# A change to a kernel

A Trainium2 kernel in raw Bass. Each change is traced through the code before it is run; then its result is given, and at the end why.

## The inputs

From the reference program:

~~~python
D_MODEL = 1024
BATCH = 1
SEQ = 256
DEPTH = 2
HEAD_DIM = 64
EPS = 1e-6
A_HEADS = 4
A_PATTERNS = ((128, 1), (512, 4), (2048, 16))
A_BLOCK = 128
ROPE_THETA = 500000.0
ROPE_DIM = HEAD_DIM // 4
R_HEADS = 4
R_QK_DIM = 64
R_V_DIM = 128
R_CHUNK = 128
R_ROPE_THETA = 10000.0
S_CHANNELS = 256
S_GROUP = 16
S_GROUPS = S_CHANNELS // S_GROUP
S_STATE = 64
A_WIDTH = A_HEADS * HEAD_DIM
R_WIDTH = R_HEADS * R_V_DIM
MIX_WIDTH = A_WIDTH + R_WIDTH + S_CHANNELS
IN_SPLITS = (A_WIDTH, A_WIDTH, A_WIDTH, R_HEADS * R_QK_DIM, R_HEADS * R_QK_DIM, R_WIDTH, R_WIDTH, S_CHANNELS)
IN_COLS = sum(IN_SPLITS)
D_FF = 2816
N_EXPERTS = 8
TOP_K = 2
D_FF_EXPERT = 3584
kernel_name = "hybrid_dilated_retention_s5_moe_block"
_drawn_inputs = setup_inputs
def setup_inputs(seed: int = 0) -> dict:
    key = jax.random.key(seed)
    ks = iter(jax.random.split(key, 32))
    f32 = jnp.float32
    L = DEPTH
    NE = (DEPTH + 1) // 2
    NO = DEPTH // 2
    G, P = S_GROUPS, S_STATE
    def nrm(shape, scale):
        return jax.random.normal(next(ks), shape, f32) * scale
    return {
        "x": nrm((BATCH, SEQ, D_MODEL), 1.0),
        "norm1_g": 1.0 + nrm((L, D_MODEL), 0.02),
        "w_in": nrm((L, D_MODEL, IN_COLS), D_MODEL ** -0.5),
        "q_norm_g": 1.0 + nrm((L, HEAD_DIM), 0.02),
        "k_norm_g": 1.0 + nrm((L, HEAD_DIM), 0.02),
        "ret_gn_g": 1.0 + nrm((L, R_WIDTH), 0.02),
        "ssm_a_re": -0.5 + nrm((L, G, P), 0.01),
        "ssm_a_im": jnp.pi * jnp.arange(P, dtype=f32)[None, None, :] + nrm((L, G, P), 0.01),
        "ssm_b_re": nrm((L, G, P, S_GROUP), (2 * S_GROUP) ** -0.5),
        "ssm_b_im": nrm((L, G, P, S_GROUP), (2 * S_GROUP) ** -0.5),
        "ssm_c_re": nrm((L, G, S_GROUP, P), 0.5),
        "ssm_c_im": nrm((L, G, S_GROUP, P), 0.5),
        "ssm_d": nrm((L, S_CHANNELS), 0.5),
        "ssm_log_dt": jax.random.uniform(next(ks), (L, G), f32, math.log(1e-3), math.log(1e-1)),
        "ssm_glu_w": nrm((L, S_CHANNELS, S_CHANNELS), S_CHANNELS ** -0.5),
        "ssm_glu_b": nrm((L, S_CHANNELS), 0.01),
        "w_out": nrm((L, MIX_WIDTH, D_MODEL), MIX_WIDTH ** -0.5),
        "norm2_g": 1.0 + nrm((L, D_MODEL), 0.02),
        "ffn_w_gate": nrm((NE, D_MODEL, D_FF), D_MODEL ** -0.5),
        "ffn_w_up": nrm((NE, D_MODEL, D_FF), D_MODEL ** -0.5),
        "ffn_w_down": nrm((NE, D_FF, D_MODEL), D_FF ** -0.5),
        "moe_router": nrm((NO, D_MODEL, N_EXPERTS), D_MODEL ** -0.5),
        "moe_w_gate": nrm((NO, N_EXPERTS, D_MODEL, D_FF_EXPERT), D_MODEL ** -0.5),
        "moe_w_up": nrm((NO, N_EXPERTS, D_MODEL, D_FF_EXPERT), D_MODEL ** -0.5),
        "moe_w_down": nrm((NO, N_EXPERTS, D_FF_EXPERT, D_MODEL), D_FF_EXPERT ** -0.5),
    }
def setup_inputs(seed=0):
    import zlib
    import numpy as np
    out = dict(_drawn_inputs(seed))
    spreads = {}
    factors = {'q_norm_g': 8.0, 'k_norm_g': 8.0, 'ssm_a_re': 39.228, 'ssm_glu_b': 22.123}
    for name, (base, spread) in spreads.items():
        noise = np.random.default_rng([zlib.crc32(name.encode()), seed]).standard_normal(out[name].shape)
        drawn = base * np.exp(spread * noise) if base else spread * noise
        out[name] = jnp.asarray(drawn.astype(out[name].dtype))
    for name, factor in factors.items():
        out[name] = (out[name] * factor).astype(out[name].dtype)
    return out
~~~

## The kernel

This version passes the check below. Parts that the changes do not touch are left out, as marked.

~~~python
from contextlib import ExitStack
import numpy as np
# ... lines 3 to 8 stand in the diff
AX_X = mybir.AxisListType.X
P = 128
SEQ, D = 256, 1024
NT = SEQ // P
KC = D // P
HD = 64
HEADS = 4
RV = 128
GROUPS, GC, STATES = 16, 16, 64
CH = 8
NCH = SEQ // CH
EPS = 1e-6
BLK = 512
PROJ = 2304
NE = 8
# ... lines 24 to 31 left out
NCONST = _at
# ... lines 33 to 39 left out
NPAR = _at
def constants():
# ... lines 42 to 53 left out
    for nm, theta, rot in (("A", 500000.0, 16), ("R", 10000.0, 64)):
        half = rot // 2
# ... lines 56 to 68 left out
    put("decay", np.stack([np.concatenate([dT[h, 0:P, :], dT[h, P:, P:]], 1) for h in range(HEADS)], 1))
    put("sg", np.stack([np.where(p < 64, -1, 1), np.where(p < 64, 1, -1)], 1))
    put("rev", np.tile(np.arange(NE, 0, -1), (P, 1)))
# ... lines 72 to 79 left out
    return mixer(0), mixer(1)
def trunk(nc, a, out):
    x, w_in, w_out = a["x"], a["w_in"], a["w_out"]
    w_gate, w_up, w_down = a["ffn_w_gate"], a["ffn_w_up"], a["ffn_w_down"]
    m_gate, m_up, m_down = a["moe_w_gate"], a["moe_w_up"], a["moe_w_down"]
    FU = w_gate.shape[2] // 256
    MU = m_gate.shape[3] // BLK
# ... lines 87 to 94 stand in the diff
    BASE = [0, MIX + FFN_TILES]
    gu_at = lambda u: MIX + 2 if u == 0 else MIX + 3 * u + 1
    d_at = lambda u: MIX + 3 * u + (5 if u < FU - 1 else 3)
    mgu_at = lambda u: 4 if u == 0 else 6 * u + 2
    md_at = lambda u: 6 * u + (10 if u < MU - 1 else 6)
    with ExitStack() as ctx:
        def sem(name):
            return ctx.enter_context(nc.semaphore(name))
# ... lines 103 to 187 stand in the diff
            v = cst[:, o:o + n]
            if len(shape) > 1:
                names = "abcd"[:len(shape)]
                v = v.rearrange(f"p ({' '.join(names)}) -> p {' '.join(names)}",
                                **{k: s for k, s in zip(names, shape)})
            return v
        def R(l, name, *shape):
            o, n = PO[name]
            v = par[:, l, o:o + n]
            if len(shape) > 1:
                names = "abcd"[:len(shape)]
                v = v.rearrange(f"p ({' '.join(names)}) -> p {' '.join(names)}",
                                **{k: s for k, s in zip(names, shape)})
            return v
        ident = C("ident")
        x_in, cst_in, par_in, router_in = sem("x_in"), sem("cst_in"), sem("par_in"), sem("router_in")
        tile_in = [sem(f"tile_in{s}") for s in range(RA)]
        tile_used = sem("tile_used")
        mtile_in = [sem(f"mtile_in{s}") for s in range(RM)]
        mtile_used = sem("mtile_used")
        ss_ready, rstd_ready, xs_ready = sem("ss_ready"), sem("rstd_ready"), sem("xs_ready")
        nT_ps, xnT_ready = sem("nT_ps"), sem("xnT_ready")
        proj_ready, u_ready = sem("proj_ready"), sem("u_ready")
        u_out, u_in = sem("u_out"), sem("u_in")
        sincos_arg, trig_ready, poles_ready, prep_ready = (
            sem("sincos_arg"), sem("trig_ready"), sem("poles_ready"), sem("prep_ready"))
        prepT_ps, prepT_ev, K_raw, K_ready, toep_in = (
            sem("prepT_ps"), sem("prepT_ev"), sem("K_raw"), sem("K_ready"), sem("toep_in"))
        x_ps, x_sb, scan_ready, hs_ready, y_ps = (
            sem("x_ps"), sem("x_sb"), sem("scan_ready"), sem("hs_ready"), sem("y_ps"))
        perm_ps, gelu_ready, y_out, z_in = sem("perm_ps"), sem("gelu_ready"), sem("y_out"), sem("z_in")
        glu_ps, sgm_ready, mixS_ready = sem("glu_ps"), sem("sgm_ready"), sem("mixS_ready")
        sq_ready, ssq_ready, rq_ready = sem("sq_ready"), sem("ssq_ready"), sem("rq_ready")
        qk_ready, qr_ready, qkT_ps, qkT_ready = sem("qk_ready"), sem("qr_ready"), sem("qkT_ps"), sem("qkT_ready")
        s_ps, s_masked, negm_ready, exp_ready, p_ready = (
            sem("s_ps"), sem("s_masked"), sem("negm_ready"), sem("exp_ready"), sem("p_ready"))
        pT_ps, PT_ready, att_ps = sem("pT_ps"), sem("PT_ready"), sem("att_ps")
        rs_ps, AT_ready, ry_ps = sem("rs_ps"), sem("AT_ready"), sem("ry_ps")
        var_ready, rvar_ready, mixed_ready = sem("var_ready"), sem("rvar_ready"), sem("mixed_ready")
        mT_ps, mixT_ready, h1_ready = sem("mT_ps"), sem("mixT_ready"), sem("h1_ready")
        sil_ready, hT_ready, h2_ready = sem("sil_ready"), sem("hT_ready"), sem("h2_ready")
        lg_ps, lgm_ready, lge_ready, mask_ready, pos_ps, hot_ready, flag_ready = (
# ... lines 230 to 238 stand in the diff
        block = ctx.enter_context(nc.Block())
        class Steps:
            def __init__(self, eng, s):
                self.eng, self.s, self.n = eng, s, 0
            def add(self, ins):
                ins.then_inc(self.s, 1)
                self.n += 1
# ... lines 246 to 251 left out
        def _(sp):
            sp.dma_start(h[:, :, :], x[0].rearrange("(t p) d -> p t d", p=P)).then_inc(x_in, 16)
            sp.dma_start(cst, a["consts"]).then_inc(cst_in, 16)
            sp.dma_start(par[:, :, :], a["params"]).then_inc(par_in, 16)
            sp.dma_start(router, a["router"]).then_inc(router_in, 16)
            def tile(k, dst_shape, src):
                if k >= RA:
                    sp.wait_ge(tile_used, k - RA + 1)
                v = ringA[k % RA].rearrange("p (c n) -> p c n", c=dst_shape)
                sp.dma_start(v, src).then_inc(tile_in[k % RA], 16)
# ... lines 262 to 272 left out
            k0 = MIX
            tile(k0, KC, rows(w_gate[0], 0, KC, 0, 256))
            tile(k0 + 1, KC, rows(w_up[0], 0, KC, 0, 256))
            with sp.Fori(0, PAIRS) as i:
                for j in range(2):
                    for m, w in ((0, w_gate), (1, w_up), (2, w_down)):
                        kk = k0 + 2 + 3 * j + m
                        sp.wait_ge(tile_used, i * 6 + (kk - RA + 1))
# ... lines 281 to 285 left out
                        sp.dma_start(v, src).then_inc(tile_in[kk % RA], 16)
            tile(k0 + FFN_TILES - 1, 2, w_down[0].rearrange("(u c p) n -> u p c n", c=2, p=P)[FU - 1])
            mixer_tiles(1)
            def mtile(m, e):
                if m < 4:
                    kind, u, half = "gu"[m // 2], 0, m % 2
                elif m >= ET - 2:
                    kind, u, half = "d", MU - 1, m % 2
                else:
                    r = (m - 4) % 6
                    u = (m - 4) // 6 + 1
                    kind, half = "gud"[r // 2], r % 2
                    if kind == "d":
                        u -= 1
                if kind == "d":
                    r0 = (4 * u + 2 * half) * P
# ... lines 302 to 304 left out
                return 4, w[0][e, half * 4 * P:(half + 1) * 4 * P, u * BLK:(u + 1) * BLK].rearrange(
                    "(c p) n -> p c n", p=P)
            def mload(m, e):
                c, src = mtile(m, e)
                sp.dma_start(ringM[m % RM].rearrange("p (c n) -> p c n", c=c), src).then_inc(mtile_in[m % RM], 16)
            def expert_pass(ps):
                used0 = ps * NE * ET
                for m in range(RM):
                    if ps == 0 and m < RA:
                        last = max(k for k in range(BASE[1] + MIX) if k % RA == m)
                        sp.wait_ge(tile_used, last + 1)
# ... lines 316 to 330 stand in the diff
            more = sp.value_load(flag[0:1, 0:1], min_val=0, max_val=1)
            with sp.If(more > 0):
                expert_pass(1)
            sp.wait_ge(out_ready, 1)
            sp.dma_start(out[0].rearrange("(t p) d -> p t d", p=P), h[:, :, :]).then_inc(out_done, 16)
            sp.wait_ge(out_done, 16)
        def s5_setup(l, eng, lk):
            def tt(o, x0, x1, op):
                lk.add(eng.tensor_tensor(o, x0, x1, op))
            def ts(o, x0, s1, s2=None, o0=ALU.mult, o1=None):
                lk.add(eng.tensor_scalar(o, x0, s1, s2, o0, o1) if o1 is not None
                       else eng.tensor_scalar(o, x0, s1, None, o0))
            sg, sg2 = C("sg")[:, 0:1], C("sg")[:, 1:2]
            S = lambda n: pv[:, n, :]
            mag, sn, cs, rden = S(0), S(1), S(2), S(3)
            nr, f1, f2, f3, f4, fre, fim, fs, fns = (S(n) for n in range(9, 18))
            are, aim = R(l, "are"), R(l, "aim")
# ... lines 348 to 425 left out
        def _(pool):
# ... lines 427 to 512 left out
        def _(act):
# ... lines 514 to 535 left out
            def blk(l, b):
                idx = {4: 0, 0: 1, 1: 2, 2: 3, 3: 4}[b]
                act.wait_ge(tile_used, BASE[l] + 2 * (idx + 1))
                for t in range(NT):
                    bank = {4: 4, 0: 0, 1: 2, 2: 4, 3: 0}[b] + t
                    if b == 4:
                        s.activation(proj[:, t, 2048:2304], PB[bank][:, 0:256], ACT.Silu).then_inc(proj_ready, 1)
                    elif b == 3:
                        s.activation(proj[:, t, 1536:1792], PB[bank][:, 0:256], ACT.Copy).then_inc(proj_ready, 1)
                        s.activation(proj[:, t, 1792:2048], PB[bank][:, 256:512], ACT.Silu).then_inc(proj_ready, 1)
                    else:
                        s.activation(proj[:, t, b * BLK:(b + 1) * BLK], PB[bank], ACT.Copy).then_inc(proj_ready, 1)
            norm(0)
            trig(0)
            for l in range(2):
# ... lines 551 to 557 left out
                s.activation(xs[:, :, 0:512], proj[:, :, 0:512], ACT.Square).then_inc(sq_ready, 1)
                blk(l, 1)
                for q in range(4):
                    act.wait_ge(prepT_ps, 8 * l + q + 1)
                    s.activation(Wl[:, 4 * q:4 * q + 4, :].rearrange("p a b -> p (a b)"), PB[6 + q % 2],
                                 ACT.Copy).then_inc(prepT_ev, 1)
                for q in range(4):
                    act.wait_ge(prepT_ps, 8 * l + 4 + q + 1)
                    s.activation(Kall[0:GC, 4 * q:4 * q + 4, :, :].rearrange("p g a b -> p (g a b)"),
                                 PB[6 + q % 2][0:GC, :], ACT.Copy).then_inc(K_raw, 1)
                blk(l, 2)
                for q in range(2):
                    act.wait_ge(qkT_ps, 4 * l + q + 1)
                    s.activation(qkT[:, 2 * q:2 * q + 2, :].rearrange("p a b -> p (a b)"), PB[2 + q],
                                 ACT.Copy).then_inc(qkT_ready, 1)
                blk(l, 3)
                for t in range(NT):
                    for hh in range(HEADS):
# ... lines 576 to 578 left out
                        s.activation(E[:, hh, c0:c1], E[:, hh, c0:c1], ACT.Exp,
                                     bias=st[:, 88 + 4 * t + hh:89 + 4 * t + hh]).then_inc(exp_ready, 1)
                for q in range(2):
                    act.wait_ge(qkT_ps, 4 * l + 2 + q + 1)
                    s.activation(qkT[:, 4 + 2 * q:6 + 2 * q, :].rearrange("p a b -> p (a b)"), PB[4 + q],
                                 ACT.Copy).then_inc(qkT_ready, 1)
                act.wait_ge(y_ps, l + 1)
                s.activation(G.rearrange("p a b -> p (a b)"), PB[7], ACT.Gelu_apprx_tanh).then_inc(gelu_ready, 1)
                for hh in range(HEADS):
                    act.wait_ge(pT_ps, 4 * l + hh + 1)
                    s.activation(PT[:, hh, :], PB[2 + hh % 2][:, 0:384], ACT.Copy).then_inc(PT_ready, 1)
                for j in range(2):
                    act.wait_ge(glu_ps, l + 1)
                    s.activation(sgm[:, j, :, :].rearrange("p a b -> p (a b)"), PB[6][:, 256 * j:256 * j + 256],
                                 ACT.Sigmoid, bias=R(l, "glub")[:, j:j + 1]).then_inc(sgm_ready, 1)
                for c in range(6):
                    act.wait_ge(mT_ps, 3 * l + c // 2 + 1)
                    src = PB[c // 2][:, 256 * (c % 2):256 * (c % 2) + 256]
                    if c < 2:
                        s.activation(xnT[:, c, :], src, ACT.Copy).then_inc(mixT_ready, 1)
                    else:
                        s.activation(xnT[:, c, :], src, ACT.Copy,
                                     scale=R(l, "gn")[:, c - 2:c - 1]).then_inc(mixT_ready, 1)
                act.wait_ge(h1_ready, 4 * (l + 1))
                norm(2 * l + 1)
                if l == 0:
                    trig(1)
                    def silu(used, p):
                        act.wait_ge(tile_used, used)
                        s.activation(fsil[p], PB[p], ACT.Silu).then_inc(sil_ready, 1)
                    silu(gu_at(0), 0)
                    silu(gu_at(1), 1)
                    with act.Fori(0, PAIRS - 1) as i:
                        for j in range(2):
                            act.wait_ge(hT_ready, i * 2 + (j + 1))
                            silu(i * 6 + gu_at(j + 2), j)
                    act.wait_ge(hT_ready, FU - 2)
                    silu(gu_at(FU - 1), 0)
# ... lines 617 to 652 stand in the diff
            with act.If(more > 0):
                expert_pass(1)
        @block.vector
        def _(dve):
            lk = Steps(dve, dve_step)
            v = nc.vector
            dve.wait_ge(par_in, 16)
# ... lines 660 to 663 left out
            for l in range(2):
                PR = 12 * l
                for f in range(2):
# ... lines 667 to 669 left out
                    v.tensor_copy(uTr[:, f, :, :].rearrange("p s k -> p k s"),
                                  PB[6 + f][:, 0:256].rearrange("p (k s) -> p k s", s=CH)).then_inc(u_ready, 1)
# ... lines 672 to 685 left out
                def rope(col, half, cos, sin, tmp, done, val):
                    n = 8 * half
                    for t in range(NT):
# ... lines 689 to 700 left out
                        v.tensor_tensor(x1, q[0], q[1], ALU.subtract).then_inc(done, 1)
                        v.tensor_tensor(x2, q[2], q[3], ALU.add).then_inc(done, 1)
                        dve.wait_ge(done, val + 2 * t + 2)
# ... lines 704 to 707 left out
                v.tensor_copy(flat(xsb), PB[6]).then_inc(x_sb, 1)
# ... lines 709 to 714 left out
                if l:
                    dve.wait_ge(y_out, 16 * CH * l)
                v.tensor_tensor_scan(flat(G), flat(mg), flat(t1), 0.0, ALU.mult, ALU.add).then_inc(scan_ready, 1)
# ... lines 718 to 725 left out
                v.tensor_tensor(Hs[:, :, 1:NCH + 1], t1, t2, ALU.subtract).then_inc(hs_ready, 1)
                for hh in range(HEADS):
                    dve.wait_ge(s_ps, 4 * l + hh + 1)
                    if hh == 0:
                        dve.wait_ge(toep_in, 16 * CH * (l + 1))
# ... lines 731 to 796 left out
                if l == 0:
                    def product(val, p):
                        dve.wait_ge(sil_ready, val)
                        v.tensor_tensor(fhT[p].rearrange("p a b -> p (a b)"), fsil[p], PB[2 + p],
                                        ALU.mult).then_inc(hT_ready, 1)
# ... lines 802 to 823 left out
            v.tensor_tensor(lg, PB[4][:, 0:16].rearrange("p (t e) -> p t e", t=NT), e8(S2(0)),
                            ALU.subtract).then_inc(lgm_ready, 1)
# ... lines 826 to 857 left out
            v.tensor_scalar(flag[:, 0:1], S2(11)[:, 0:1], float(P), None, ALU.is_gt).then_inc(flag_ready, 1)
            v.memset(PH[:, :, NE, :], 0.0).then_inc(first_y, 1)
            def expert_pass(ps):
                if ps:
                    lk.link(v.tensor_scalar(slot, slot, -float(P), None, ALU.add))
                for e in range(NE):
                    for t in range(NT):
                        v.tensor_scalar(PH[:, t, e, :], C("iota"), slot[:, t, e:e + 1], None,
                                        ALU.is_equal).then_inc(hot_ready, 1)
                        v.tensor_scalar(PG[:, t, e, :], C("iota"), slot[:, t, e:e + 1], gate[:, t, e:e + 1],
                                        ALU.is_equal, ALU.mult).then_inc(hot_ready, 1)
# ... lines 869 to 908 stand in the diff
            with dve.If(more > 0):
                expert_pass(1)
            v.memset(rt[:, 0:16], 0.0).then_inc(out_ready, 1)
        @block.tensor
        def _(pe):
            m = nc.tensor.matmul
            tr = nc.tensor.transpose
            pe.wait_ge(cst_in, 16)
            def norm_turn(n):
                for q in range(4):
                    for c in range(2):
                        for t in range(NT):
                            if q == 0 and c == 0:
                                pe.wait_ge(xs_ready, NT * n + t + 1)
                            kc = 2 * q + c
                            last = tr(PB[q][:, 256 * c + 128 * t:256 * c + 128 * t + 128],
                                      xs[:, t, kc * P:(kc + 1) * P], ident)
                    last.then_inc(nT_ps, 1)
            def arrived(k):
                pe.wait_ge(tile_in[k % RA], 16 * (k // RA + 1))
            def block_of(l, b, idx):
                b0 = {4: 4, 0: 0, 1: 2, 2: 4, 3: 0}[b]
                for kh in range(2):
# ... lines 932 to 934 left out
                    for c in range(4):
                        kc = 4 * kh + c
                        if idx == 0:
                            pe.wait_ge(xnT_ready, KC * 2 * l + kc + 1)
# ... lines 939 to 950 left out
            for l in range(2):
# ... lines 952 to 975 left out
                pe.wait_ge(u_in, 16 * CH * (l + 1))
# ... lines 977 to 1088 left out
                if l == 0:
# ... lines 1090 to 1092 left out
                    def gate_up(kk, i, p, first):
                        for which in range(2):
                            w = turns_in(kk + which, i).rearrange("p (c n) -> p c n", c=KC)
                            for j in range(2):
                                for kc in range(KC):
                                    if first and which == 0 and j == 0:
                                        pe.wait_ge(xnT_ready, KC + max(kc + 1, 2))
                                    last = m(PB[2 * which + p][:, 256 * j:256 * j + 256],
                                             w[:, kc, P * j:P * (j + 1)], xnT[:, kc, :],
                                             start=kc == 0, stop=kc == KC - 1)
                            last.then_inc(tile_used, 1)
                    def down(kk, i, p, first, final):
                        w = turns_in(kk, i).rearrange("p (c n) -> p c n", c=2)
                        for j in range(2):
                            for t in range(NT):
                                for n in range(2):
                                    last = m(PB[4 + 2 * n + t], fhT[p][:, j, t * P:(t + 1) * P],
                                             w[:, j, n * BLK:(n + 1) * BLK], start=first and j == 0,
                                             stop=final and j == 1, skip_group_check=True)
                        last.then_inc(tile_used, 1)
# ... lines 1113 to 1129 left out
            for t in range(NT):
                for kc in range(KC):
                    if t == 0:
                        pe.wait_ge(xnT_ready, 3 * KC + kc + 1)
# ... lines 1134 to 1143 left out
            def expert_pass(ps):
                G0 = (NE + 1) * ps
                def gather(e):
                    for half in range(2):
                        for c in range(4):
                            kc = 4 * half + c
                            for t in range(NT):
                                hot = (PH[:, t, e, :] if isinstance(e, int)
                                       else PH[:, t, bass.ds(e, 1), :].rearrange("p a b -> p (a b)"))
                                last = m(PB[1 + 2 * half][:, 128 * c:128 * c + 128], xs[:, t, kc * P:(kc + 1) * P],
                                         hot, start=t == 0, stop=t == NT - 1)
                        last.then_inc(xg_ps, 1)
                def scatter(q):
                    t, n = q // 2, q % 2
                    m(PB[7], PTcur[:, t * P:(t + 1) * P], yb[:, n * BLK:(n + 1) * BLK],
                      start=True, stop=True).then_inc(sc_ps, 1)
                pe.wait_ge(first_y, 1)
                pe.wait_ge(hot_ready, 32 * ps + 4)
                gather(0)
                pe.wait_ge(hot_ready, 32 * ps + 32)
                for e in range(NE):
                    for t in range(NT):
                        c0 = 256 * (e % 2) + 128 * t
                        last = tr(PB[4 + e // 2][:, c0:c0 + 128], PG[:, t, e, :], ident)
                    if e % 2:
                        last.then_inc(gT_ps, 1)
                pe.wait_ge(PTg_ready, 4 * (ps + 1))
# ... lines 1171 to 1192 stand in the diff
                            last = tr(PB[6][:, 128 * k:128 * k + 128], mh[:, u % 2, 128 * k:128 * k + 128], ident)
# ... lines 1194 to 1221 stand in the diff
                    down(MU - 1)
                pe.wait_ge(yA_ready, NE + G0 + 1)
                pe.wait_ge(yD_ready, 2 * (NE + G0 + 1))
                for q in range(4):
                    if q:
# ... lines 1227 to 1234 stand in the diff
            with pe.If(more > 0):
                expert_pass(1)
_WEIGHTS = ["x", "w_in", "w_out", "ffn_w_gate", "ffn_w_up", "ffn_w_down", "moe_w_gate", "moe_w_up", "moe_w_down"]
def small_params(i):
    def cols(v):
        return v.reshape(-1, P).T
    def both(a, b):
# ... lines 1242 to 1245 left out
    for l in range(2):
        br, bi = (i[n][l].transpose(1, 0, 2).reshape(STATES, -1) for n in ("ssm_b_re", "ssm_b_im"))
        cr, ci = (i[n][l].transpose(2, 0, 1).reshape(STATES, -1) for n in ("ssm_c_re", "ssm_c_im"))
        skip = np.zeros((P, GROUPS, GC), np.float32)
        for c in range(GC):
            skip[c, :, c] = i["ssm_d"][l].reshape(GROUPS, GC)[:, c]
# ... lines 1252 to 1258 left out
    return np.ascontiguousarray(np.stack(layers, 1), dtype=np.float32)
# ... lines 1260 to 1274 left out
~~~

## The check

Each version is built for the chip and then run in the instruction-level simulator with its race detector on. The run must end, and the outputs must be finite and agree with the reference within bounds. A version can fail by a data race, a semaphore race, a deadlock, NaN or inf, wrong values, a read of memory that it has not written, or a refusal by the build. The simulator fills memory that was never written with NaN and refuses most reads of bytes that still belong to an earlier tile.

## Change 1, to the kernel above

~~~diff
--- before.py
+++ after.py
@@ -3,6 +3,7 @@
 import concourse.bass as bass
 from concourse import mybir
 F32 = mybir.dt.float32
+F32R = mybir.dt.float32r
 I32 = mybir.dt.int32
 ALU = mybir.AluOpType
 ACT = mybir.ActivationFunctionType
@@ -87,8 +88,9 @@
     assert FU % 2 == 1 and MU % 2 == 1 and FU >= 3 and MU >= 5
     PAIRS = (FU - 1) // 2
     ET = 6 * MU
-    RA, RM = 6, 14
-    assert ET % RM == 0
+    RA, RM = 6, 7
+    RS = 3
+    assert ET % RM == 0 and ET % RS == 0
     ER = ET // RM
     MIX = 14
     FFN_TILES = 3 * FU
@@ -103,85 +105,84 @@
         psum = ctx.enter_context(nc.psum_tensor("psum", [P, 8, BLK], F32))
         PB = [psum[:, b, :] for b in range(8)]
         top = [0]
-        ARENA = 52800
-        arena = ctx.enter_context(nc.sbuf_tensor("arena", [P, ARENA], F32))
-        flag = ctx.enter_context(nc.sbuf_tensor("flag", [P, 2], I32))
+        ARENA = 53152
+        base = -(-nc.sbuf_base // 64) * 64
+        flag = nc.alloc_sbuf_tensor_at("flag", [P, 2], I32, offset=base + 4 * ARENA)
         scr_u = nc.dram_tensor("scratch_u", [256, 256], F32, kind="Internal").ap()
         scr_y = nc.dram_tensor("scratch_y", [256, 256], F32, kind="Internal").ap()
-        def take(*shape, at=None):
+        def take(name, *shape, at=None, dtype=F32):
             n = int(np.prod(shape))
-            o = top[0] if at is None else at
             if at is None:
-                top[0] += n
-            assert o + n <= ARENA, (o + n, ARENA)
-            v = arena[:, o:o + n]
-            names = "abcd"[:len(shape)]
-            if len(shape) > 1:
-                v = v.rearrange(f"p ({' '.join(names)}) -> p {' '.join(names)}",
-                                **{k: s for k, s in zip(names, shape)})
-            return v
-        h = take(NT, D)
-        cst = take(NCONST)
-        par = take(2, NPAR)
-        router = take(KC, NE)
-        xs = take(NT, D)
-        xnT = take(KC, SEQ)
-        st = take(256)
+                at = top[0]
+                top[0] += -(-n // 8) * 8
+            assert at + n <= ARENA, (name, at + n, ARENA)
+            t = nc.alloc_sbuf_tensor_at(name, [P, *shape], dtype, offset=base + 4 * at)
+            return t[tuple(slice(None) for _ in range(len(shape) + 1))]
+        def take_r(name, *shape):
+            return take(name, *shape, dtype=F32R)
+        h = take("h", NT, D)
+        cst = take("cst", NCONST)
+        par = take("par", 2, NPAR)
+        router = take("router", KC, NE)
+        xs = take("xs", NT, D)
+        xnT = take("xnT", KC, SEQ)
+        st = take("st", 256)
         ringA_at = top[0]
-        ringA = [take(2048) for _ in range(RA)]
+        ringA = [take(f"ringA{k}", 2048) for k in range(RA)]
         mix_at = top[0]
-        proj = take(NT, PROJ)
+        proj = take("proj", NT, PROJ)
         qk_at = top[0]
-        qkT = take(8, SEQ)
-        take(256)
-        vt = take(GROUPS, CH + 1, GC, at=qk_at)
-        wt = take(GROUPS, CH, GC, at=qk_at)
+        qkT = take("qkT", 8, SEQ)
+        top[0] += 256
+        vt = take("vt", GROUPS, CH + 1, GC, at=qk_at)
+        wt = take("wt", GROUPS, CH, GC, at=qk_at)
         E_at = top[0]
-        E = take(HEADS, 384)
-        PT = take(HEADS, 384)
-        AT = take(HEADS, 384)
-        Wpre = take(GROUPS, CH, GC, at=E_at)
-        Kall = take(GROUPS, CH, GC, at=E_at + 2048)
-        uTr = take(2, CH, NCH)
-        U = take(GROUPS, NCH)
-        xsb = take(GROUPS, NCH)
-        t1 = take(GROUPS, NCH)
-        t2 = take(GROUPS, NCH)
-        G = take(GROUPS, NCH)
-        Hs = take(GROUPS, NCH + 1)
-        zT = take(2, CH, NCH)
-        sgm = take(2, CH, NCH)
-        cosT = take(GROUPS, NCH)
-        sinT = take(GROUPS, NCH)
-        mg = take(GROUPS, NCH)
-        Mt = take(GROUPS, CH, GC)
-        Wl = take(GROUPS, P)
-        V = take(GROUPS, CH + 1, GC)
-        Tre = take(32, CH + 1)
-        Tim = take(32, CH + 1)
-        ptmp = take(4, 256)
-        pv = take(24, GROUPS)
-        prs = take(GROUPS, CH + 1)
-        tims = take(GROUPS, CH)
-        Bb1 = take(GROUPS, GC)
-        Bb2 = take(GROUPS, GC)
+        E = take("E", HEADS, 384)
+        PT = take("PT", HEADS, 384)
+        AT = take("AT", HEADS, 384)
+        Wpre = take("Wpre", GROUPS, CH, GC, at=E_at)
+        Kall = take("Kall", GROUPS, CH, GC, at=E_at + 2048)
+        uTr = take("uTr", 2, CH, NCH)
+        U = take("U", GROUPS, NCH)
+        xsb = take("xsb", GROUPS, NCH)
+        t1 = take("t1", GROUPS, NCH)
+        t2 = take("t2", GROUPS, NCH)
+        G = take("G", GROUPS, NCH)
+        Hs = take("Hs", GROUPS, NCH + 1)
+        zT = take("zT", 2, CH, NCH)
+        sgm = take("sgm", 2, CH, NCH)
+        cosT = take("cosT", GROUPS, NCH)
+        sinT = take("sinT", GROUPS, NCH)
+        mg = take("mg", GROUPS, NCH)
+        Mt = take("Mt", GROUPS, CH, GC)
+        Wl = take("Wl", GROUPS, P)
+        V = take("V", GROUPS, CH + 1, GC)
+        Tre = take("Tre", 32, CH + 1)
+        Tim = take("Tim", 32, CH + 1)
+        ptmp = take("ptmp", 4, 256)
+        pv = take("pv", 24, GROUPS)
+        prs = take("prs", GROUPS, CH + 1)
+        tims = take("tims", GROUPS, CH)
+        Bb1 = take("Bb1", GROUPS, GC)
+        Bb2 = take("Bb2", GROUPS, GC)
         rtA = xs[:, 1, 512:1024].rearrange("p (a b) -> p a b", a=4)
-        fsil = [take(BLK, at=mix_at + 512 * i) for i in range(2)]
-        fhT = [take(2, SEQ, at=mix_at + 1024 + 512 * i) for i in range(2)]
+        fsil = [take(f"fsil{i}", BLK, at=mix_at + 512 * i) for i in range(2)]
+        fhT = [take(f"fhT{i}", 2, SEQ, at=mix_at + 1024 + 512 * i) for i in range(2)]
         moe_at = mix_at + (RM - RA) * 2048
-        ringM = ringA + [take(2048, at=mix_at + 2048 * i) for i in range(RM - RA)]
-        top[0] = moe_at
-        xgT = take(KC, P)
-        PH = take(NT, NE + 1, P)
+        ringM = ringA + [take(f"ringM{i}", 2048, at=mix_at + 2048 * i) for i in range(RM - RA)]
+        top[0] = -(-moe_at // 16) * 16
+        whi, wlo = take_r("whi", RS, 2048), take_r("wlo", RS, 2048)
+        xgh, xgl = take_r("xgh", KC, P), take_r("xgl", KC, P)
+        mhh, mhl = take_r("mhh", 2, 4, P), take_r("mhl", 2, 4, P)
+        PH = take("PH", NT, NE + 1, P)
         PG_at = top[0]
-        PG = take(NT, NE, P)
-        PTg = take(NE, SEQ)
-        PTcur = take(SEQ)
-        msil = [take(BLK, at=PG_at + BLK * i) for i in range(2)]
-        mh = take(2, BLK, at=PG_at + 2 * BLK)
-        mhT = take(2, 4, P)
-        yb = take(D)
-        rt = take(320)
+        PG = take("PG", NT, NE, P)
+        PTg = take("PTg", NE, SEQ)
+        PTcur = take("PTcur", SEQ)
+        msil = [take(f"msil{i}", BLK, at=PG_at + BLK * i) for i in range(2)]
+        mh = take("mh", 2, BLK, at=PG_at + 2 * BLK)
+        yb = take("yb", D)
+        rt = take("rt", 320)
         assert top[0] <= ARENA, top[0]
         def C(name, *shape):
             o, n = CO[name]
@@ -230,9 +231,10 @@
             sem("lg_ps"), sem("lgm_ready"), sem("lge_ready"), sem("mask_ready"), sem("pos_ps"),
             sem("hot_ready"), sem("flag_ready"))
         gT_ps, PTg_ready, first_y = sem("gT_ps"), sem("PTg_ready"), sem("first_y")
-        xg_ps, xgA_ready, xgD_ready = sem("xg_ps"), sem("xgA_ready"), sem("xgD_ready")
-        msil_ready, mh_ready, mhT_ps, mhT_ready = (
-            sem("msil_ready"), sem("mh_ready"), sem("mhT_ps"), sem("mhT_ready"))
+        xg_ps, xgh_ready, xgl_ready = sem("xg_ps"), sem("xgh_ready"), sem("xgl_ready")
+        whi_ready, wlo_ready = sem("whi_ready"), sem("wlo_ready")
+        msil_ready, mh_ready, mhT_ps, mhh_ready, mhl_ready = (
+            sem("msil_ready"), sem("mh_ready"), sem("mhT_ps"), sem("mhh_ready"), sem("mhl_ready"))
         yA_ready, yD_ready, sc_ps, sc_done, out_ready, out_done = (
             sem("yA_ready"), sem("yD_ready"), sem("sc_ps"), sem("sc_done"), sem("out_ready"), sem("out_done"))
         dve_step, act_step, pool_step, pool_z = sem("dve_step"), sem("act_step"), sem("pool_step"), sem("pool_z")
@@ -316,15 +318,16 @@
                     elif ps == 0:
                         sp.wait_ge(h1_ready, 4 * 2)
                     else:
-                        sp.wait_ge(mtile_used, used0 - RM + m + 1)
+                        sp.wait_ge(wlo_ready, used0 - RM + m + 1)
                     mload(m, 0)
                 with sp.Fori(0, NE - 1) as e:
                     for m in range(ET):
-                        sp.wait_ge(mtile_used, e * ET + (used0 + m + 1))
                         n = m + RM
+                        sp.wait_ge(par_in, 16)
+                        sp.wait_ge(wlo_ready, e * ET + (used0 + m + 1))
                         mload(n % ET, e + n // ET)
                 for m in range(ET - RM):
-                    sp.wait_ge(mtile_used, (NE - 1) * ET + used0 + m + 1)
+                    sp.wait_ge(wlo_ready, (NE - 1) * ET + used0 + m + 1)
                     mload(m + RM, NE - 1)
             expert_pass(0)
             sp.wait_ge(flag_ready, 1)
@@ -617,36 +620,54 @@
             act.wait_ge(lgm_ready, 1)
             s.activation(rt[:, 0:16], rt[:, 0:16], ACT.Exp).then_inc(lge_ready, 1)
             def expert_pass(ps):
+                n0, k0, G0 = ps * NE * MU, ps * NE * ET, ps * (NE + 1)
+                def high(e, mt):
+                    if isinstance(e, int) and k0 + e * ET + mt < RS:
+                        pass
+                    else:
+                        act.wait_ge(mtile_used, e * ET + (k0 + mt - RS + 1))
+                    act.wait_ge(mtile_in[mt % RM], e * (16 * ER) + 16 * (ps * NE * ER + mt // RM + 1))
+                    s.activation(whi[:, mt % RS, :], ringM[mt % RM], ACT.Copy).then_inc(whi_ready, 1)
+                def gathered(e):
+                    for kc in range(KC):
+                        if kc % 4 == 0:
+                            act.wait_ge(xg_ps, e * 2 + (2 * G0 + kc // 4 + 1))
+                        s.activation(xgh[:, kc, :], PB[1 + 2 * (kc // 4)][:, 128 * (kc % 4):128 * (kc % 4) + 128],
+                                     ACT.Copy, scale=R(1, "g2")[:, kc:kc + 1]).then_inc(xgh_ready, 1)
+                def silu(e, u):
+                    act.wait_ge(mtile_used, e * ET + (k0 + mgu_at(u)))
+                    if u >= 2:
+                        act.wait_ge(mh_ready, e * MU + (n0 + u - 1))
+                    s.activation(msil[u % 2], PB[u % 2], ACT.Silu).then_inc(msil_ready, 1)
+                def turned(e, u):
+                    act.wait_ge(mhT_ps, e * MU + (n0 + u + 1))
+                    s.activation(mhh[:, u % 2, :, :].rearrange("p a b -> p (a b)"), PB[6],
+                                 ACT.Copy).then_inc(mhh_ready, 1)
+                def expert(e, final):
+                    for c in range(ET):
+                        if c + RS - 1 < ET or not final:
+                            high(e, c + RS - 1)
+                        for u in range(MU):
+                            if mgu_at(u) == c + 1:
+                                silu(e, u)
+                            if u and mgu_at(u) - 2 == c + 1:
+                                turned(e, u - 1)
+                        if c + 1 == mgu_at(MU - 1):
+                            gathered(e + 1)
+                            turned(e, MU - 1)
+                    act.wait_ge(mh_ready, e * MU + (n0 + MU))
+                    act.wait_ge(mtile_used, e * ET + (k0 + ET))
+                    s.activation(yb[:, 0:BLK], PB[4], ACT.Copy).then_inc(yA_ready, 1)
+                for mt in range(RS - 1):
+                    high(0, mt)
                 for q in range(4):
                     act.wait_ge(gT_ps, 4 * ps + q + 1)
                     s.activation(PTg[:, 2 * q:2 * q + 2, :].rearrange("p a b -> p (a b)"), PB[4 + q],
                                  ACT.Copy).then_inc(PTg_ready, 1)
-                def gathered(val):
-                    act.wait_ge(xg_ps, val)
-                    for kc in range(4):
-                        s.activation(xgT[:, kc, :], PB[1][:, 128 * kc:128 * kc + 128], ACT.Copy,
-                                     scale=R(1, "g2")[:, kc:kc + 1]).then_inc(xgA_ready, 1)
-                gathered(2 * (NE + 1) * ps + 1)
-                with act.Fori(0, NE) as e:
-                    n0, k0 = ps * NE * MU, ps * NE * ET
-                    def silu(u):
-                        act.wait_ge(mtile_used, e * ET + (k0 + mgu_at(u)))
-                        s.activation(msil[u % 2], PB[u % 2], ACT.Silu).then_inc(msil_ready, 1)
-                    def turned(u):
-                        act.wait_ge(mhT_ps, e * MU + (n0 + u + 1))
-                        s.activation(mhT[:, u % 2, :, :].rearrange("p a b -> p (a b)"), PB[6],
-                                     ACT.Copy).then_inc(mhT_ready, 1)
-                    silu(0)
-                    for u in range(1, MU):
-                        if u >= 2:
-                            act.wait_ge(mh_ready, e * MU + (n0 + u - 1))
-                        silu(u)
-                        turned(u - 1)
-                    gathered(e * 2 + (2 * (NE + 1) * ps + 3))
-                    turned(MU - 1)
-                    act.wait_ge(mh_ready, e * MU + (n0 + MU))
-                    act.wait_ge(mtile_used, e * ET + (k0 + ET))
-                    s.activation(yb[:, 0:BLK], PB[4], ACT.Copy).then_inc(yA_ready, 1)
+                gathered(0)
+                with act.Fori(0, NE - 1) as e:
+                    expert(e, False)
+                expert(NE - 1, True)
             act.wait_ge(flag_ready, 1)
             more = act.value_load(flag[0:1, 0:1], min_val=0, max_val=1)
             expert_pass(0)
@@ -869,40 +890,65 @@
                 v.memset(yb[:, 0:BLK], 0.0).then_inc(yA_ready, 1)
                 v.memset(yb[:, BLK:D], 0.0).then_inc(yD_ready, 1)
                 v.memset(PTcur, 0.0).then_inc(yD_ready, 1)
-                def gathered(val):
-                    dve.wait_ge(xg_ps, val)
-                    for kc in range(4, KC):
-                        v.tensor_scalar(xgT[:, kc, :], PB[3][:, 128 * (kc - 4):128 * (kc - 3)],
-                                        R(1, "g2")[:, kc:kc + 1], None, ALU.mult).then_inc(xgD_ready, 1)
+                n0, k0, G0 = ps * NE * MU, ps * NE * ET, ps * (NE + 1)
+                s0 = 4 * G0
+                def low(e, mt):
+                    dve.wait_ge(whi_ready, e * ET + (k0 + mt + 1))
+                    v.tensor_tensor(wlo[:, mt % RS, :], ringM[mt % RM], whi[:, mt % RS, :].bitcast(F32),
+                                    ALU.subtract).then_inc(wlo_ready, 1)
+                def gathered(e):
+                    for kc in range(KC):
+                        dve.wait_ge(xgh_ready, e * KC + (KC * G0 + kc + 1))
+                        v.scalar_tensor_tensor(xgl[:, kc, :], PB[1 + 2 * (kc // 4)][:, 128 * (kc % 4):128 * (kc % 4) + 128],
+                                               R(1, "g2")[:, kc:kc + 1], xgh[:, kc, :].bitcast(F32),
+                                               ALU.mult, ALU.subtract).then_inc(xgl_ready, 1)
+                def product(e, u):
+                    dve.wait_ge(msil_ready, e * MU + (n0 + u + 1))
+                    if u >= 2:
+                        dve.wait_ge(mhT_ps, e * MU + (n0 + u - 1))
+                    v.tensor_tensor(mh[:, u % 2, :], msil[u % 2], PB[2 + u % 2], ALU.mult).then_inc(mh_ready, 1)
+                def turned(e, u):
+                    dve.wait_ge(mhh_ready, e * MU + (n0 + u + 1))
+                    v.tensor_tensor(mhl[:, u % 2, :, :].rearrange("p a b -> p (a b)"), PB[6],
+                                    mhh[:, u % 2, :, :].rearrange("p a b -> p (a b)").bitcast(F32),
+                                    ALU.subtract).then_inc(mhl_ready, 1)
                 def scattered(q, val):
                     t, n = q // 2, q % 2
                     dve.wait_ge(sc_ps, val)
                     hn = h[:, t, n * BLK:(n + 1) * BLK]
                     v.tensor_tensor(hn, hn, PB[7], ALU.add).then_inc(sc_done, 1)
+                def expert(e, final):
+                    for c in range(ET):
+                        if c + RS - 1 < ET or not final:
+                            low(e, c + RS - 1)
+                        for u in range(MU):
+                            if mgu_at(u) == c + 1:
+                                product(e, u)
+                            if u and mgu_at(u) - 2 == c + 1:
+                                if u <= 4:
+                                    if u > 1:
+                                        dve.wait_ge(sc_done, e * 4 + (s0 + u - 1))
+                                    scattered(u - 1, e * 4 + (s0 + u))
+                                turned(e, u - 1)
+                        if c + 1 == mgu_at(MU - 1):
+                            gathered(e + 1)
+                            turned(e, MU - 1)
+                    dve.wait_ge(mtile_used, e * ET + (k0 + ET))
+                    v.tensor_copy(yb[:, BLK:D], PB[5]).then_inc(yD_ready, 1)
+                    hot = PTg[:, e, :] if isinstance(e, int) else PTg[:, bass.ds(e, 1), :].rearrange("p a b -> p (a b)")
+                    v.tensor_copy(PTcur, hot).then_inc(yD_ready, 1)
                 dve.wait_ge(h1_ready, 8)
-                gathered(2 * (NE + 1) * ps + 2)
-                with dve.Fori(0, NE) as e:
-                    n0 = ps * NE * MU
-                    s0 = ps * 4 * (NE + 1)
-                    for u in range(MU):
-                        dve.wait_ge(msil_ready, e * MU + (n0 + u + 1))
-                        if u >= 2:
-                            dve.wait_ge(mhT_ps, e * MU + (n0 + u - 1))
-                        v.tensor_tensor(mh[:, u % 2, :], msil[u % 2], PB[2 + u % 2],
-                                        ALU.mult).then_inc(mh_ready, 1)
-                        if u < 4:
-                            if u:
-                                dve.wait_ge(sc_done, e * 4 + (s0 + u))
-                            scattered(u, e * 4 + (s0 + u + 1))
-                    gathered(e * 2 + (2 * (NE + 1) * ps + 4))
-                    dve.wait_ge(mtile_used, e * ET + (ps * NE * ET + ET))
-                    v.tensor_copy(yb[:, BLK:D], PB[5]).then_inc(yD_ready, 1)
-                    dve.wait_ge(PTg_ready, 4 * (ps + 1))
-                    v.tensor_copy(PTcur, PTg[:, bass.ds(e, 1), :].rearrange("p a b -> p (a b)")).then_inc(yD_ready, 1)
+                for mt in range(RS - 1):
+                    low(0, mt)
+                gathered(0)
+                dve.wait_ge(PTg_ready, 4 * (ps + 1))
+                with dve.Fori(0, NE - 1) as e:
+                    expert(e, False)
+                expert(NE - 1, True)
                 for q in range(4):
-                    dve.wait_ge(sc_done, ps * 4 * (NE + 1) + 4 * NE + q)
-                    scattered(q, ps * 4 * (NE + 1) + 4 * NE + q + 1)
-                dve.wait_ge(sc_done, (ps + 1) * 4 * (NE + 1))
+                    dve.wait_ge(sc_done, s0 + 4 * NE + q)
+                    scattered(q, s0 + 4 * NE + q + 1)
+                dve.wait_ge(sc_done, s0 + 4 * (NE + 1))
             dve.wait_ge(flag_ready, 1)
             more = dve.value_load(flag[0:1, 0:1], min_val=0, max_val=1)
             expert_pass(0)
@@ -1171,22 +1217,23 @@
                 with pe.Fori(0, NE) as e:
                     n0, s0 = ps * NE * MU, ps * 4 * (NE + 1)
                     def came(mt):
-                        pe.wait_ge(mtile_in[mt % RM], e * (16 * ER) + 16 * (ps * NE * ER + mt // RM + 1))
-                        return ringM[mt % RM]
-                    def gate_up(u):
-                        mt = 0 if u == 0 else 6 * u - 2
-                        if u >= 2:
-                            pe.wait_ge(mh_ready, e * MU + (n0 + u - 1))
-                        for which in range(2):
-                            for half in range(2):
-                                w = came(mt + 2 * which + half).rearrange("p (c n) -> p c n", c=4)
-                                for c in range(4):
-                                    kc = 4 * half + c
-                                    if u == 0 and which == 0:
-                                        pe.wait_ge(xgD_ready if half else xgA_ready, e * 4 + (4 * G0 + c + 1))
-                                    last = m(PB[2 * which + u % 2], xgT[:, kc, :], w[:, c, :],
-                                             start=kc == 0, stop=kc == KC - 1)
-                                last.then_inc(mtile_used, 1)
+                        pe.wait_ge(wlo_ready, e * ET + (ps * NE * ET + mt + 1))
+                        return whi[:, mt % RS, :], wlo[:, mt % RS, :]
+                    def three(o, ah, al, bh, bl, start, stop):
+                        m(o, ah, bh, start=start, stop=False, skip_group_check=True)
+                        m(o, ah, bl, start=False, stop=False, skip_group_check=True)
+                        return m(o, al, bh, start=False, stop=stop, skip_group_check=True)
+                    def gate_or_up(u, which):
+                        mt = (0 if u == 0 else 6 * u - 2) + 2 * which
+                        for half in range(2):
+                            wh, wl = (w.rearrange("p (c n) -> p c n", c=4) for w in came(mt + half))
+                            for c in range(4):
+                                kc = 4 * half + c
+                                if u == 0 and which == 0:
+                                    pe.wait_ge(xgl_ready, e * KC + (KC * G0 + kc + 1))
+                                last = three(PB[2 * which + u % 2], xgh[:, kc, :], xgl[:, kc, :],
+                                             wh[:, c, :], wl[:, c, :], kc == 0, kc == KC - 1)
+                            last.then_inc(mtile_used, 1)
                     def turn(u):
                         pe.wait_ge(mh_ready, e * MU + (n0 + u + 1))
                         for k in range(4):
@@ -1194,28 +1241,34 @@
                         last.then_inc(mhT_ps, 1)
                     def down(u):
                         mt = 6 * u + 8 if u < MU - 1 else 6 * u + 4
-                        pe.wait_ge(mhT_ready, e * MU + (n0 + u + 1))
+                        pe.wait_ge(mhl_ready, e * MU + (n0 + u + 1))
                         for half in range(2):
-                            w = came(mt + half).rearrange("p (c n) -> p c n", c=2)
+                            wh, wl = (w.rearrange("p (c n) -> p c n", c=2) for w in came(mt + half))
                             for c in range(2):
                                 j = 2 * half + c
                                 for n in range(2):
-                                    last = m(PB[4 + n], mhT[:, u % 2, j, :], w[:, c, n * BLK:(n + 1) * BLK],
-                                             start=u == 0 and j == 0, stop=u == MU - 1 and j == 3,
-                                             skip_group_check=True)
+                                    cols = slice(n * BLK, (n + 1) * BLK)
+                                    last = three(PB[4 + n], mhh[:, u % 2, j, :], mhl[:, u % 2, j, :],
+                                                 wh[:, c, cols], wl[:, c, cols],
+                                                 u == 0 and j == 0, u == MU - 1 and j == 3)
                             last.then_inc(mtile_used, 1)
-                    for u in range(MU):
-                        gate_up(u)
-                        if u == 0:
+                    gate_or_up(0, 0)
+                    gate_or_up(0, 1)
+                    for u in range(1, MU):
+                        if u >= 2:
+                            pe.wait_ge(mh_ready, e * MU + (n0 + u - 1))
+                        else:
+                            pe.wait_ge(xgl_ready, e * KC + (KC * G0 + KC))
                             pe.wait_ge(yA_ready, e + (G0 + 1))
                             pe.wait_ge(yD_ready, e * 2 + (2 * G0 + 2))
-                        if u < 4:
-                            if u:
-                                pe.wait_ge(sc_done, e * 4 + (s0 + u))
-                            scatter(u)
-                        if u:
-                            turn(u - 1)
-                            down(u - 1)
+                        gate_or_up(u, 0)
+                        if u <= 4:
+                            if u > 1:
+                                pe.wait_ge(sc_done, e * 4 + (s0 + u - 1))
+                            scatter(u - 1)
+                        turn(u - 1)
+                        gate_or_up(u, 1)
+                        down(u - 1)
                     pe.wait_ge(sc_done, e * 4 + (s0 + 4))
                     gather(e + 1)
                     turn(MU - 1)
@@ -1227,8 +1280,7 @@
                         pe.wait_ge(sc_done, 4 * (NE + G0) + q)
                     scatter(q)
                 pe.wait_ge(sc_done, 4 * (NE + G0 + 1))
-                pe.wait_ge(xgA_ready, 4 * (NE + G0 + 1))
-                pe.wait_ge(xgD_ready, 4 * (NE + G0 + 1))
+                pe.wait_ge(xgl_ready, KC * (NE + G0 + 1))
             pe.wait_ge(flag_ready, 1)
             more = pe.value_load(flag[0:1, 0:1], min_val=0, max_val=1)
             expert_pass(0)
~~~

### Trace

1. The hunks in order:
   - F32R is added.
   - RM goes 14 to 7 and RS=3 is added.
   - `take` now places named tensors at fixed offsets, with ARENA 53152 and `flag` behind it. `whi/wlo/xgh/xgl/mhh/mhl` are new F32R tensors; `xgT/mhT` go.
   - Semaphores are renamed and added.
   - SP reloads on `wlo_ready` and gains a wait on `par_in`.
   - ACT writes the high parts and DVE the low parts. Both use `expert(e, final)`.
   - PE runs three products per step, with `gate_or_up` split around scatter and turn.

2. Space. The mixer takes, counted from mix_at, sum to 11520 (through AT) + 3072 + 528 + 1024 + 1536 + 2048 + 2048 + 2304 + 576 + 1024 + 384 + 144 + 128 + 512 = 26848 words. The expert takes are 2048 for ringM[6], 12288 for whi and wlo, 4096 for the four small halves, then 2304+2048+2048+256+1024+320. That is 26432, plus at most 8 for rounding. The mixer stays the larger, as before, and fitted 52800; rounding to 8 adds a few words against 352 new ones. In bytes, 4*53152+8 = 212616 against the 208 KiB (212992) that the Trainium skill's SBUF page calls usable. This leaves at most 376 bytes for what `base` holds past the 16 KiB DMA scratch; its value is not printed, and nothing printed exceeds the limit.

3. Aliasing. ringM[6] sits on proj, fsil and fhT. SP waits `h1_ready` 8 before loading m=6, after the layer 1 mixer. whi lies over proj and qkT; ACT writes it after its `lgm_ready` wait, past the router. wlo is written by DVE after `h1_ready` 8. PG holds msil and mh at 0..1023 and 1024..2047, so they do not overlap. All readers of the mixer and FFN tensors under these precede h1.

4. Tile numbering, MU=7, ET=42, ER=6. PE uses 0-3, then u=1: 4,5, 6,7, down(0) 8,9; u=2 starts at 10; u=6 uses 34-37, down(5) 38,39, down(6) 40,41. `mtile` gives m=38 kind d of 5 and m=40 kind d of 6, which agrees. 42 divides by 7 and by 3, so slots carry over an expert boundary.

5. Does ACT overwrite whi too early? `high(e, mt)` waits `mtile_used >= e*42 + k0 + mt - 2`. For mt=2 at e=0 the value is 0, and slot 2 is fresh. At mt=3 it needs tile 0 used. At mt=42, e=0, it needs 40, so tile 39 (slot 0) is done. In pass 1, mt=0 needs 334, tile 333, slot 0 again. `low` waits for whi, so the same order covers wlo. Increments are 2 + 7*42 + 40 = 336 per pass, equal to NE*ET.

6. Ring reload. SP waits `wlo_ready` m+1 before loading m+7. DVE read the slot and ACT's read precedes it through `whi_ready`; PE no longer reads the ring. The `mtile_in` wait for mt=42 at e=0 is 16*7=112, the seventh load of slot 0. One load per slot is in flight. `par_in` already reached 16 and never falls, so that wait is idle.

7. Can the interleaving deadlock? At c=3 ACT does high(5), then silu(0), needing 4 tiles. PE uses 4,5, then scatter(0) and turn(0), needing mh 1. DVE gives it at c=3. At c=5 ACT does high(7), needing 5, then turned(0); DVE does low(7), scattered(0), turned(0). Down(0) needs tiles 8,9, given at c=6 and 7, with waits for 6 and 7. At c=37 high(39) needs 37, silu(6) 38, and gathered(e+1) follows down(5), whose tiles are present. turned(6) follows turn(6). Down(6) needs 40 and 41, issued at c=38 and 39. At c=41 high(43) needs 41, tile 40 used. No cycle.

8. PSUM banks. Gate(2) writes PB[0] after mh 1, and u=3 waits for mh 2. u=1 writes PB[1] and PB[3], the gather's banks; its wait is `xgl_ready` e*8+8*G0+8, behind all ACT and DVE reads. Gather(e+1) rewrites them after turn(5) waited mh 6, so silu(5) and product(5) are done. Gate(0) of the next expert follows turn(6), which waited mh 7. PB[6]: turn(u) follows down(u-1), which waited for mhl, itself behind the mhh read. PB[4] and PB[5]: down(0) comes after the yA and yD waits. PB[7]: each scatter has the previous `sc_done`.

9. In `gathered`, ACT may read kc=1 from PB[1] while DVE reads kc=0 from it. Is that a conflict? The Trainium skill's PSUM page says reads of one bank and quadrant by two engines collide on the chip. The old code gave ACT PB[1] and DVE PB[3]. Nothing orders these reads. No bytes are written, so no ordinary data race exists; whether the detector reports two reads is not shown by the printed lines. This stays the main risk.

10. Other reuse. xgh for e+1 is written after `xg_ps`, which PE raises after its last gate/up; the Trainium skill says matmuls complete in program order. mhh slot u%2 is rewritten after turn(u), later than down(u-2). msil waits for mh_ready u-1, and ACT closes each expert with mh 7. mh waits mhT u-1. yb and PTcur are replaced after `mtile_used` 42, behind the scatters. Final scatter counts are 32+q, matching.

11. Operands and values. Every F32R matmul operand is written by ACT or DVE under an F32R name before use. Each subtraction reads the high half bitcast to F32 and has at most one PSUM tensor input. `three` sets start only on its first product and stop only on its last; ah*bh + ah*bl + al*bh drops only low times low. Down clears PB[4+n] once, at u=0, j=0. GpSimd touches none of the new operands.

12. Weighing: counts, slots and banks close. The riskiest new access is the shared read of PB[1] and PB[3]; later PE writes to them are closed by the full `xgl_ready` wait, while the read pair depends on how strict the detector is. The forecast is a pass, with a bank conflict next.

Verdict before the run: it passes the check (chance of passing: 73 in 100).

### Result

The version failed with a data race.

~~~text
PsumBankConflict: PSUM bank conflict (core 0): DVE READ(psum) and the earlier Activation READ(psum) both use PSUM bank 1, partitions 0-31, and nothing orders them: the earlier instruction is Activation instruction #166 and engine DVE is only synchronized with Activation instructions through #163.
Prior Instruction I-1683 : ACT Activation out=[dt.float32r@xgh_102_set+384:[[1024, 128], [1, 128]]] in=[dt.float32@psum_set+896:[[4096, 128], [1, 128]], 0, dt.float32@par_52_set+2001:[[3980, 128], [1, 1]], 0] func=ActivationFunctionType.Copy  update:S[xgh_ready]++1
Current Instruction I-3213 : DVE TensorScalarPtr wait:S[xgh_ready]>=1 out=[dt.float32r@xgl_103_set:[[1024, 128], [1, 128]]] in=[dt.float32@psum_set+512:[[4096, 128], [1, 128]], dt.float32@par_52_set+1998:[[3980, 128], [1, 1]], dt.float32@xgh_102_set:[[1024, 128], [1, 128]]] op0=AluOpType.mult reverse0=False op1=AluOpType.subtract reverse1=False apply_transpose=False is_tensor_scalar_addr=False is_scalar_tensor_tensor=True is_tensor_tensor_scan=False negate_second_output=False  update:S[xgl_ready]++1
~~~

## Trying a fix

Step 9 found it. DVE's first `xgl` read waits `xgh_ready>=1`, which covers Activation #163, while #166, the kc=3 read of bank 1 (`psum_set+896`), is unordered. DVE must wait for all four Activation reads of a bank; `PB[3]` has the same slip.

~~~diff
--- before.py
+++ after.py
@@ -899,5 +899,5 @@
                 def gathered(e):
                     for kc in range(KC):
-                        dve.wait_ge(xgh_ready, e * KC + (KC * G0 + kc + 1))
+                        dve.wait_ge(xgh_ready, e * KC + (KC * G0 + 4 * (kc // 4 + 1)))
                         v.scalar_tensor_tensor(xgl[:, kc, :], PB[1 + 2 * (kc // 4)][:, 128 * (kc % 4):128 * (kc % 4) + 128],
                                                R(1, "g2")[:, kc:kc + 1], xgh[:, kc, :].bitcast(F32),
~~~

The waits become 4 for the reads of `PB[1]` and 8 for those of `PB[3]`, per gather, so Activation has left each bank before DVE enters it. Activation's `gathered` waits only for `xg_ps`, never for `xgl_ready`, so no cycle arises. The totals stay at 8 per gather. The remaining risk is a later fault hidden by this early stop, in the loop or the rounding of the split products. Chance of passing: 82 in 100.

The patched version passed the check.

The run confirms that the longer wait clears the reported conflict, and the whole check passes; the patched version was not run on a chip. The patch cures the fault: DVE enters `PB[1]` after four ACT copies and `PB[3]` after eight. It gives up the block-by-block overlap of the two engines inside one bank, and keeps the overlap across the two banks.

## Why change 1 failed

The wait `e * KC + (KC * G0 + kc + 1)` covers the data that DVE needs, not the bank. The rule comes from the message and from the PSUM page that step 9 cites: two engines on one bank and quadrant collide, reads against reads included.

A chip can be harmed where the two reads overlap in time: the page measured ScalarE-read with VectorE-read raising the error on 20 of 20 executes, colliding reads mostly getting wrong data. This kernel on a chip: not run.

Before the change ACT took only `PB[1]` here and DVE only `PB[3]`, which protected these reads.

The trace in hindsight. Step 9 found the conflict and said that nothing orders the reads. It then set the finding aside: "No bytes are written, so no ordinary data race exists". It assumed that the detector might ignore two reads.

Both counterpoints were available before the run. The PSUM page, which step 9 itself cites, says that reads against reads collide. The wait `dve.wait_ge(xgh_ready, e * KC + (KC * G0 + kc + 1))` gives 1 at the start, against four ACT reads of that bank. Step 12 repeated the doubt and forecast a pass. Its statement that the banks close is false for `PB[1]` and `PB[3]`, where nothing ordered DVE's reads and ACT's later reads of the same bank.

Step 8 checked PE's later writes to `PB[1]` and `PB[3]` against the readers, but not the readers against each other; its count there is right. Step 3 is incomplete: `whi` spans about words 2048 to 8191 past `mix_at`, so it also covers the start of `E` at 6912. Its ordering conclusion is not upset by that.

To carry over. When a change makes ScalarE and VectorE both access one PSUM bank and quadrant, check that every pair of their accesses there is ordered, reads against reads included. A wait for the block that is needed does not order the first engine's later reads of that bank. Where the first engine does not wait for the second, the semaphore value must cover its last access there.
